# A change to a kernel

A Trainium2 kernel in Tile for eight cores. Each change is traced through the code before it is run; then its result is given, and at the end why.

## The inputs

From the reference program:

~~~python
D_MODEL = 1024
BATCH = 1
SEQ = 256
DEPTH = 1
D_CONV = D_MODEL // 2
CONV_WIDTH = 31
N_RNN_HEADS = 4
RNN_HEAD_DIM = 128
D_RNN = N_RNN_HEADS * RNN_HEAD_DIM
RNN_CHUNK = 64
N_ATT_HEADS = 8
D_LATENT = 128
ATT_HEAD_DIM = 64
D_ATT = N_ATT_HEADS * ATT_HEAD_DIM
N_IDX_HEADS = 4
IDX_HEAD_DIM = 64
TOPK_MAX = 256
Q_BLOCK = 128
N_BUCKETS = 32
MAX_EXACT = N_BUCKETS // 2
MAX_DISTANCE = 128
N_EXPERTS = 32
TOPK_EXPERTS = 4
D_EXPERT = 256
D_SHARED = 256
ROUTE_SCALE = 2.5
MOE_BLOCK = 128
N_BRANCH = 3
DEEPNORM_ALPHA = (2 * DEPTH) ** 0.25
DEEPNORM_BETA = (8 * DEPTH) ** -0.25
LN_EPS = 1e-5
SPLITS = (2 * D_CONV,
          D_RNN, D_RNN, D_RNN, D_RNN,
          N_ATT_HEADS * D_LATENT, D_LATENT,
          N_IDX_HEADS * IDX_HEAD_DIM, IDX_HEAD_DIM, N_IDX_HEADS,
          N_BRANCH * D_MODEL)
N_IN = sum(SPLITS)
kernel_name = "hybrid_conv_hgrn2_dsa_moe_deepnorm"
~~~

The reference program's inputs, by name, type and shape, before any split over the cores:

~~~text
x: bfloat16 [1, 256, 1024]
ln_in_g: bfloat16 [1024]
ln_in_b: bfloat16 [1024]
w_in: bfloat16 [1, 1024, 7620]
b_in: bfloat16 [1, 7620]
conv_dw: bfloat16 [1, 31, 512]
conv_b: bfloat16 [1, 512]
conv_ln_g: bfloat16 [1, 512]
conv_ln_b: bfloat16 [1, 512]
w_conv_proj: bfloat16 [1, 512, 1024]
hgrn_gamma: bfloat16 [1, 512]
hgrn_norm_g: bfloat16 [1, 512]
w_rnn_proj: bfloat16 [1, 512, 1024]
kv_norm_g: bfloat16 [1, 128]
w_uv: bfloat16 [1, 8, 128, 64]
w_att_proj: bfloat16 [1, 512, 1024]
rel_bias: bfloat16 [32, 8]
w_out: bfloat16 [1, 1024, 1024]
ln_mix_g: bfloat16 [1, 1024]
ln_mix_b: bfloat16 [1, 1024]
router_w: bfloat16 [1, 1024, 32]
router_b: bfloat16 [1, 32]
w_expert_gu: bfloat16 [1, 32, 1024, 512]
w_expert_dn: bfloat16 [1, 32, 256, 1024]
w_shared_gu: bfloat16 [1, 1024, 512]
w_shared_dn: bfloat16 [1, 256, 1024]
ln_ffn_g: bfloat16 [1, 1024]
ln_ffn_b: bfloat16 [1, 1024]
~~~

## The kernel

This version passes the check below. Parts that the changes do not touch are left out, as marked.

~~~python
import contextlib
import math
import numpy as np
import concourse.bass as bass
from concourse import mybir
F32 = mybir.dt.float32
F16 = mybir.dt.float16
BF = mybir.dt.bfloat16
AL = mybir.AluOpType
AF = mybir.ActivationFunctionType
AX = mybir.AxisListType
EPS = 1e-5
ALPHA = 2.0 ** 0.25
NEG = -1e30
def input_shard_spec():
    ax = ("core_a", "core_b", "hbm")
    return {
        "x": (None, ax, None),
        "w_expert_gu": (None, ax, None, None),
        "w_expert_dn": (None, ax, None, None),
        "rel_bias": (None, ax),
    }
def _bucket(n):
    nf = np.maximum(n, 1).astype(np.float32)
    large = 16 + (np.log(nf / np.float32(16)) / np.float32(math.log(8.0)) * 16).astype(np.int32)
    return np.where(n < 16, n, np.minimum(large, 31))
def kernel(tc, ins, outs):
    nc = tc.nc
    out = outs[0]
    V, S_, P_, T_ = nc.vector, nc.scalar, nc.gpsimd, nc.tensor
    pid = nc.sync.partition_id()
    pih = pid // 2
    w_in = ins["w_in"][0].rearrange("(k p) n -> p k n", p=128)
    b_in = ins["b_in"][0]
    GR = [list(range(8))]
    TAGS = dict(l1n="ln", l2n="ln", l3n="ln", l1sq="lsq", l2sq="lsq", l3sq="lsq", z1="z", z2="z", m1="fT", m2_="th", pe="gmx", qa="qa", ol="qa",
# ... lines 37 to 78 left out
    NC = 18
# ... lines 80 to 103 left out
    d_row = nc.dram_tensor("d_row", [512], BF)
    with tc.sbuf_pool(name="sb", bufs=1) as sb, tc.psum_pool(name="pp", bufs=8) as pp:
        def ps(dt=F32):
            return pp.tile([128, 512 if dt == F32 else 1024], dt, name="ps", tag="ps")
        def t(name, shape, dt=F32):
            return sb.tile(shape, dt, name=name, tag=TAGS.get(name, name))
        lda = nc.scalar.dma_start
        dep = mybir.DependencyInfo(mybir.DependencyClass.Sync, mybir.DependencyReason.DATA)
        gate = [None]
        def ld(out, in_):
            i = nc.sync.dma_start(out=out, in_=in_)
            if gate[0] is not None:
                tc.add_manual_dep(i.ins, gate[0].ins.name, dep, reason="load window")
            return i
# ... lines 118 to 120 left out
        V.memset(P64[:], 0.0)
        dws = t("dws", [16, 2, 64], BF)
        V.memset(dws[:], 0.0)
        xo = t("xo", [128, 256], BF)
        ld(out=xo[:], in_=ins["x"][0].rearrange("(p i) (q c) -> (i q) p c", i=2, q=4))
        Cb1 = t("Cb1", [128, 368], BF); lda(out=Cb1[:], in_=d_cb1[:, :])
        gb = t("gb", [4, 6, 256], BF)
        def gbload(j, n, f=ld):
            v = ins[n] if len(ins[n].shape) == 1 else ins[n][0]
            f(out=gb[:, j], in_=v.rearrange("(q c) -> q c", q=4))
        B64 = t("B64", [119, 64], BF)
# ... lines 132 to 136 left out
        gbload(0, "ln_in_g", lda)
        Cf = t("Cf", [128, 292]); ld(out=Cf[:], in_=d_cf[:, :])
        def wload(name, off, n):
            w = t(name, [128, 8, n], BF)
            ld(out=w[:], in_=w_in[:, :, bass.ds(off, n)])
            return w
        lp(out=P64[26:34], in_=ins["conv_b"][0].rearrange("(r c) -> r c", c=64))
        wix = t("wix", [128, 8, 452], BF); ld(out=wix[:], in_=w_in[:, :, 4096:4548])
        wrm = t("wrm", [1, 2]); S_.activation(wrm[:], one32[:, 0:2], AF.Tanh)
        I16 = Cb1[:, 0:128].bitcast(F16)
        rep = Cb1[0:4, 128:256]
        ld(out=pcs[:], in_=d_pc[bass.ds(pid, 1)].rearrange("o p c -> (o p) c"))
        wrf = wload("wrf", 1536 + 128 * pih, 128)
        ld(out=P64[34:35, 0:4], in_=b_in[4544:4548].rearrange("(o p) -> o p", o=1))
        for row, n in ((0, "kv_norm_g"), (2, "conv_ln_g"), (10, "conv_ln_b"), (18, "hgrn_norm_g")):
            k = 2 if row == 0 else 8
            ld(out=P64[row:row + k], in_=ins[n][0].rearrange("(r c) -> r c", c=64))
        ld(out=dws[0:15], in_=ins["conv_dw"][0, 0:30, bass.ds(64 * pid, 64)].rearrange("(i j) c -> i j c", j=2))
        ld(out=dws[15:16, 0], in_=ins["conv_dw"][0, 30:31, bass.ds(64 * pid, 64)])
        rbc = t("rbc", [33, 1], BF)
        V.memset(rbc[:], 1.0)
        ld(out=rbc[0:32], in_=ins["rel_bias"][:, :])
        ohs = t("ohs", [33, 512], BF); ld(out=ohs[:], in_=d_oh[:, :])
        cms = pcs[0:32, 4 * NC + 128:]
        Cb2 = t("Cb2", [128, 1152], BF)
        def loads_1():
            wcv = t("wcv", [128, 8, 128], BF)
            ld(out=wcv[:, :, 0:64], in_=w_in[:, :, bass.ds(64 * pid, 64)])
            ld(out=wcv[:, :, 64:128], in_=w_in[:, :, bass.ds(512 + 64 * pid, 64)])
            oth = 256 * pih + 64 - 64 * pid
            wvg = t("wvg", [128, 8, 192], BF)
            ld(out=wvg[:, :, 0:64], in_=w_in[:, :, bass.ds(2048 + 64 * pid, 64)])
            ld(out=wvg[:, :, 64:128], in_=w_in[:, :, bass.ds(2048 + oth, 64)])
            ld(out=wvg[:, :, 128:192], in_=w_in[:, :, bass.ds(2560 + 64 * pid, 64)])
            return wcv, wvg
        def loads_2():
            wuv = t("wuv", [128, 64], BF)
            ld(out=wuv[:], in_=ins["w_uv"][0, bass.ds(pid, 1)].rearrange("o p v -> (o p) v"))
            waq = wload("waq", 3072 + 128 * pid, 128)
            ld(out=Cb2[:], in_=d_cb2[:, :])
            wg = [wload("wg0", 4548 + 128 * pid, 128)]
            return waq, wg, wuv
        def loads_3():
            wcr = t("wcr", [128, 8, 128], BF)
            ld(out=wcr[0:64], in_=ins["w_conv_proj"][0].rearrange("(r p) n -> p r n", p=64)[:, :, bass.ds(128 * pid, 128)])
            ld(out=wcr[64:128], in_=ins["w_rnn_proj"][0].rearrange("(r p) n -> p r n", p=64)[:, :, bass.ds(128 * pid, 128)])
            wat = t("wat", [128, 8, 128], BF)
            for hf in range(2):
                ld(out=wat[64 * hf:64 * hf + 64], in_=ins["w_att_proj"][0].rearrange("(r p) n -> p r n", p=64)[:, :, bass.ds(128 * pid, 128)])
            wo = t("wo", [128, 1024], BF)
            ld(out=wo[:], in_=ins["w_out"][0, bass.ds(128 * pid, 128), :])
            wr = t("wr", [128, 8, 32], BF)
            ld(out=wr[:], in_=ins["router_w"][0].rearrange("(k p) n -> p k n", p=128))
            rbb = t("rbb", [32, 32], BF)
            ld(out=rbb[:], in_=ins["router_b"][0:1, :].broadcast_to([32, 32]))
            return wcr, wat, wo, wr, rbb
        wgu = t("wgu", [128, 4, 8, 512], BF)
# ... lines 194 to 196 left out
        def load_gu(e, js=(0, 1)):
            v = ins["w_expert_gu"][0, e].rearrange("(k p) n -> p k n", p=128)
            for j in js:
                ld(out=wgu[:, e, 4 * j:4 * j + 4], in_=v[:, 4 * j:4 * j + 4])
        def load_dn(e):
            ld(out=wdn[:, e], in_=ins["w_expert_dn"][0, e].rearrange("(k p) n -> p k n", p=128))
        def load_sh():
            v = ins["w_shared_gu"][0].rearrange("(k p) n -> p k n", p=128)
            ld(out=wsg[:, :, 0:32], in_=v[:, :, bass.ds(32 * pid, 32)])
            ld(out=wsg[:, :, 32:64], in_=v[:, :, bass.ds(256 + 32 * pid, 32)])
            ld(out=wsd[:], in_=ins["w_shared_dn"][0, bass.ds(32 * pid, 32), :])
        hTh = t("hTh", [128, 8, 256], F16); hTl = t("hTl", [128, 8, 256], F16)
        pk1 = t("pk1", [128, 8, 2, 32], F16); pkc = t("pkc", [128, 8, 2, 32], F16)
# ... lines 210 to 219 left out
        part = sb.tile([128, 2, 2, 1024], F16, name="part", tag="part")
        mpart = sb.tile([128, 2, 1024], F16, name="mpart", tag="mpart")
        c_half = t("c_half", [128, 32]); V.memset(c_half[:], -0.5)
        onef = t("onef", [128, 128]); V.memset(onef[:], 1.0)
        hlf = t("hlf", [128, 2]); V.memset(hlf[:, 0:1], 0.5); V.memset(hlf[:, 1:2], 1.0)
        eps2 = t("eps2", [1, 3]); V.memset(eps2[:], 0.0); V.memset(eps2[:, 1:2], EPS)
        with tc.collective(replica_groups=GR, shared_outs=[hTh[:], hTl[:], pk1[:], pkc[:], mkT[:], cst[:], crT[:], atT[:], zr[:], h2T[:], grv[:], fin[:], cnr[:]], sems=18) as cc:
            def ag(dst, src, pat, k):
                return cc.remote_dma_broadcast_einops(dst, src, remote_sem=cc.sems[k], repeat=pat)
            gbs = t("gbs", [128, 6, 256])
            def gbcast(j, keep=False):
                q = ps()
                for h in range(2):
                    T_.matmul(q[:, 256 * h:256 * h + 256], lhsT=rep, rhs=gb[:, 2 * j + h], start=True, stop=True)
                if keep:
                    return q[:].rearrange("p (a b) -> p a b", a=2)
                S_.copy(gbs[:, 2 * j:2 * j + 2].rearrange("p a b -> p (a b)"), q[:])
            def warm(n):
                q = ps()
                for _ in range(n):
                    T_.matmul(q[:, 0:256], lhsT=wz[:, 0:128], rhs=wz[:], start=True, stop=True)
            lnp = [None]
            def lnorm(x, j, nm, dst, ssum=None, gbp=None):
                st = t(nm + "st", [128, 3]); m2 = t(nm + "m2", [128, 4])
                if ssum is None:
                    V.tensor_reduce(out=st[:, 0:1], in_=x, axis=AX.X, op=AL.add)
                else:
                    st = ssum
                sqj = t(nm + "sq", [128, 256])
                if j:
                    P_.tensor_scalar(out=st[:, 2:3], in0=st[:, 0:1], scalar1=-1.0, scalar2=None, op0=AL.mult)
                V.scalar_tensor_tensor(out=sqj[:], in0=x, scalar=1.0, in1=x, op0=AL.mult, op1=AL.mult, accum_out=st[:, 1:2])
                if not j:
                    V.tensor_scalar(out=st[:, 2:3], in0=st[:, 0:1], scalar1=-1.0, scalar2=None, op0=AL.mult)
                q = ps()
                T_.matmul(q[:, 0:3], lhsT=one32[:], rhs=eps2[:], start=True, stop=False)
                T_.matmul(q[:, 0:3], lhsT=Cf[:, 0:128], rhs=st[:], start=False, stop=True)
                if j == 0:
                    gbp = gbcast(0, True)
                    warm(6)
                else:
                    gbp = gbs[:, 2 * j:2 * j + 2]
                V.tensor_scalar(out=m2[:, 2:3], in0=q[:, 0:1], scalar1=q[:, 2:3], scalar2=q[:, 1:2], op0=AL.mult, op1=AL.add)
                lnp[0] = P_.tensor_tensor(out=m2[:, 3:4], in0=m2[:, 2:3], in1=c_half[:, 0:1], op=AL.pow)
                n = t(nm + "n", [128, 256])
                V.scalar_tensor_tensor(out=n[:], in0=x, scalar=q[:, 0:1], in1=gbp[:, 0], op0=AL.subtract, op1=AL.mult)
                for d in dst:
                    V.scalar_tensor_tensor(out=d, in0=n[:], scalar=m2[:, 3:4], in1=gbp[:, 1], op0=AL.mult, op1=AL.add)
            sp_ = [None]
            def split(src, hi, lo):
                sp_[0] = S_.copy(hi, src)
                return V.tensor_tensor(out=lo, in0=src, in1=hi, op=AL.subtract)
            last = [None]
            def own_T(hf, hi, nm, pt=False):
                lo = t(nm + "lo", [128, 256], F16)
                V.tensor_tensor(out=lo[:], in0=hf, in1=hi[:], op=AL.subtract)
                res = []
                for x, s in ((hi, "h"), (lo, "l")):
# ... lines 278 to 281 left out
                    for c in range(2):
                        last[0] = (S_.copy if s == "h" or c else V.tensor_copy)(o[:, :, c], q[:, 128 * c:128 * c + 128].rearrange("p (i q t) -> p q t i" if pt else "p (i q t) -> p q i t", i=2, q=4))
                    res.append(o)
                return [r[:].rearrange("p a b c d -> p (a b c d)") for r in res]
            with tc.manual_schedule(engines={mybir.EngineType.PE}):
                warm(11)
                ho = t("ho", [128, 256])
                hohi = t("hohi", [128, 256], F16)
                lnorm(xo[:], 0, "l1", (hohi[:], ho[:]))
                with tc.issue_after(lnp[0].ins):
                    U = t("U", [128, 288], F16); P_.memset(U[:], 0.0)
                    PT = t("PT", [128, 3, 128]); P_.memset(PT[:], 0.0)
                    I32 = t("I32", [128, 128]); P_.tensor_copy(I32[:], I16)
                    MQ = [t(f"MQ{l}", [128, 128 >> l, 2], F16 if l > 2 else F32) for l in range(7)]
                    MK = [t(f"MK{l}", [128, 128 >> l, 2], F16 if l > 2 else F32) for l in range(7)]
                    for l in range(7):
                        P_.memset(MQ[l][:, :, 0:1], 1.0)
                        P_.memset(MK[l][:, :, 1:2], 1.0)
                hoh, hol = own_T(ho[:], hohi, "ho", True)
                i0 = ag(hTh[:], hoh, "R p f -> S p R f", 0)
                i1 = ag(hTl[:], hol, "R p f -> S p R f", 1)
                def own(x, k):
                    return x[:, 32 * k:32 * k + 32]
                def hv(k, lo=False):
                    return (hTl if lo else hTh)[:, :, 32 * k:32 * k + 32]
                def projT(w, both=False):
                    q = ps()
                    xs = (False, True) if both else (False,)
                    n = 0
                    for lo in xs:
                        for k in range(8):
                            T_.matmul(q[:, 0:256], lhsT=w(k), rhs=hv(k, lo), start=(n == 0), stop=(n == 8 * len(xs) - 1)); n += 1
                    return q
                pk = ps()
                pc = ps()[:, 0:32]
                pq = ps()
                pw = ps()[:, 0:4]
                def idx(o, c0, c1):
                    n = 0
                    for x in (hoh, hol):
                        for k in range(8):
                            T_.matmul(o, lhsT=wix[:, k, c0:c1], rhs=own(x, k), start=(n == 0), stop=(n == 15)); n += 1
                q = ps()
                for j in range(2):
                    T_.matmul(q[64 * j:64 * j + 64, 0:NC], lhsT=B64[:], rhs=pcs[0:119, NC * j:NC * j + NC], start=True, stop=True, tile_position=(0, 64 * j))
                bcf = t("bcf", [128, NC]); V.tensor_copy(bcf[:], q[:, 0:NC])
                idx(pk[0:64, 0:32], 384, 448)
                warm(5)
                k1 = t("k1", [128, 2, 32], F16); ck = t("ck", [128, 2, 32], F16)
                kif = t("kif", [128, 32])
                for o_ in (0, 64):
                    V.tensor_scalar(out=kif[o_:o_ + 64], in0=pk[0:64, 0:32], scalar1=bcf[0:64, 10:11], scalar2=None, op0=AL.add)
                V.tensor_copy(k1[:, 0], kif[:])
                k1i = V.tensor_tensor(out=k1[:, 1], in0=kif[:], in1=k1[:, 0], op=AL.subtract)
                i2 = ag(pk1[:].rearrange("p r a b -> p r (a b)"), k1[:].rearrange("p a b -> p (a b)"), "R p f -> S p R f", 2)
                idx(pq[:, 0:32], 128, 256)
                idx(pq[:, 32:64], 256, 384)
                n = 0
                for x in (hoh, hol):
                    for k in range(8):
                        T_.matmul(pw[0:32], lhsT=own(x, k), rhs=wix[:, k, 448:452], start=(n == 0), stop=False); n += 1
                T_.matmul(pw[0:32], lhsT=Cb1[0:35, 336:368], rhs=P64[:, 0:4], start=False, stop=True)
                iw32 = t("iw32", [32, 4]); S_.copy(iw32[:], pw[0:32])
                pw = ps()[:, 0:4]
                idx(pc, 0, 128)
                warm(4)
                with tc.issue_after(k1i.ins):
                    bch = t("bch", [128, NC]); V.tensor_scalar(out=bch[:], in0=bcf[:], scalar1=0.5, scalar2=None, op0=AL.mult)
                    qif = t("qif", [128, 2, 32]); qih = t("qih", [128, 2, 32], F16); qil = t("qil", [128, 2, 32], F16)
                    for m in range(2):
                        V.tensor_scalar(out=qif[:, m], in0=pq[:, 32 * m:32 * m + 32], scalar1=bcf[:, 8 + m:9 + m], scalar2=None, op0=AL.add)
                    gate[0] = split(qif[:], qih[:], qil[:])
                sqc = t("sqc", [128, 32]); rv = t("rv", [128, 2, 32]); cn = t("cn", [128, 32])
                S_.activation(sqc[:], pc, AF.Square, bias=bcf[:, 17:18])
                T_.matmul(pw, lhsT=Cf[0:32, 164:292], rhs=iw32[:], start=True, stop=True)
                iwm = t("iwm", [128, 4]); iwc = t("iwc", [128, 1])
                V.tensor_tensor(out=iwm[:], in0=pw, in1=Cf[:, 160:164], op=AL.mult)
                iwi = V.tensor_reduce(out=iwc[:], in_=iwm[:], axis=AX.X, op=AL.add)
                q = ps()
                for j in range(2):
                    T_.matmul(q[64 * j:64 * j + 64, 0:4], lhsT=P64[:], rhs=pcs[0:35, NC * (2 + j) + 13:NC * (2 + j) + 17], start=True, stop=True, tile_position=(0, 64 * j))
                with tc.issue_after(iwi.ins):
                    bcp = t("bcp", [128, 4]); V.tensor_copy(bcp[:], q[:, 0:4])
                    bph = t("bph", [128, 4]); V.tensor_scalar(out=bph[:], in0=bcp[:], scalar1=0.5, scalar2=None, op0=AL.mult)
                    kvg = bcp[:, 1:2]
                    qsc = t("qsc", [128, 2]); V.tensor_scalar(out=qsc[:, 0:1], in0=kvg, scalar1=-128.0 ** -0.5, scalar2=None, op0=AL.mult)
                    V.tensor_tensor(out=qsc[:, 1:2], in0=qsc[:, 0:1], in1=bcf[:, 0:1], op=AL.mult)
                prs = ps()
                T_.matmul(prs[0:32, 0:1], lhsT=sqc[:], rhs=onef[:, 0:1], start=True, stop=True)
                V.tensor_scalar(out=rv[0:32, 0, 0:1], in0=prs[0:32, 0:1], scalar1=1.0 / 128, scalar2=EPS, op0=AL.mult, op1=AL.add)
                P_.tensor_tensor(out=rv[0:32, 0, 1:2], in0=rv[0:32, 0, 0:1], in1=c_half[0:32, 0:1], op=AL.pow)
                V.tensor_scalar(out=rv[0:32, 1], in0=I32[0:32, 0:32], scalar1=rv[0:32, 0, 1:2], scalar2=None, op0=AL.mult)
                V.tensor_scalar(out=cn[:], in0=pc, scalar1=bcf[:, 17:18], scalar2=None, op0=AL.add)
                wrq = wload("wrq", 1024 + 128 * pih, 128)
                gate[0] = iwi
                wcv, wvg = loads_1()
                cc.wait_inc(cc.sems[0], i0, acquire=[hTh[:]])
                pf = ps()
                for k in range(8):
                    T_.matmul(pf[:, 0:256], lhsT=wrf[:, k], rhs=hv(k), start=(k == 0), stop=False)
                cc.wait_inc(cc.sems[1], i1, acquire=[hTl[:]])
                for k in range(8):
                    T_.matmul(pf[:, 0:256], lhsT=wrf[:, k], rhs=hv(k, True), start=False, stop=(k == 7))
                fT = t("fT", [128, 256]); th = t("th", [128, 256])
                pt32 = part[:].rearrange("p a b c -> p (a b c)").bitcast(F32).rearrange("p (l x) -> p l x", x=256)
                Qf, Kf = pt32[:, 0:4], pt32[:, 4:7]
                zr16 = zr[:].rearrange("p a b c -> p (a b) c")
                Qh, Kh = zr16[:, 0:5], zr16[:, 5:10]
                S_.activation(th[:], pf[:, 0:256], AF.Tanh, bias=bch[:, 2:3], scale=0.5)
                cc.wait_inc(cc.sems[2], i2, acquire=[pk1[:]])
                psc = ps()
                for h in range(4):
                    hs = 64 * (h % 2)
                    for n, (a, b) in enumerate(((qih, 2), (qil, 2), (qih, 3))):
                        T_.matmul(psc[32 * h:32 * h + 32, 0:256], lhsT=a[hs:hs + 64, h // 2], rhs=pk1[hs:hs + 64, :, b - 2, :], start=(n == 0), stop=(n == 2), tile_position=(hs, 32 * h))
                rl = t("rl", [128, 256])
                rli = V.tensor_scalar(out=rl[:], in0=psc[:, 0:256], scalar1=0.0, scalar2=iwc[:, 0:1], op0=AL.max, op1=AL.mult)
                pq_ = ps()
                q = ps()
                for hf in range(2):
                    T_.matmul(q[64 * hf:64 * hf + 64, 0:16], lhsT=dws[:, hf], rhs=Cb1[0:16, 320:336], start=True, stop=True, tile_position=(0, 64 * hf))
                dwT = t("dwT", [128, 16], BF); S_.copy(dwT[:], q[:, 0:16])
                dg = t("dg", [128, 16, 64], BF)
                P_.tensor_tensor(out=dg[:], in0=Cb1[:, 256:320].unsqueeze(1).broadcast_to([128, 16, 64]), in1=dwT[:].unsqueeze(2).broadcast_to([128, 16, 64]), op=AL.mult)
                prb = ps()
                T_.matmul(prb[:, 0:32], lhsT=onef[0:32, :], rhs=rv[0:32, 1], start=True, stop=True)
                cn2 = t("cn2", [128, 32])
                V.tensor_tensor(out=ck[:, 0], in0=cn[:], in1=prb[:, 0:32], op=AL.mult)
                V.tensor_tensor(out=cn2[:], in0=cn[:], in1=prb[:, 0:32], op=AL.mult)
                gate[0] = V.tensor_tensor(out=ck[:, 1], in0=cn2[:], in1=ck[:, 0], op=AL.subtract)
                i17 = ag(pkc[:].rearrange("p r a b -> p r (a b)"), ck[:].rearrange("p a b -> p (a b)"), "R p f -> S p R f", 17)
                q = ps()
                T_.matmul(q[0:1, :], lhsT=rbc[:], rhs=ohs[:], start=True, stop=True)
                rrow = t("rrow", [1, 512], BF); S_.copy(rrow[:], q[0:1, :])
                lda(out=d_row[:].rearrange("(o n) -> o n", o=1), in_=rrow[:])
                HK = t("HK", [128, 256], BF)
                hkap = d_row[0:256].rearrange("(o n) -> o n", o=1).broadcast_to([128, 256])
                hkap = bass.AP(hkap.tensor, hkap.offset, [[1, 128], [1, 256]])
                nc.sync.dma_start(out=HK[:], in_=hkap)
                waq, wg, wuv = loads_2()
                warm(2)
                q = ps()
                T_.matmul(q[0:32, 0:256], lhsT=Cf[:, 128:160], rhs=rl[:], start=True, stop=True)
                for x in (False, True):
                    for k in range(8):
                        T_.matmul(pq_[:, 0:256], lhsT=wrq[:, k], rhs=hv(k, x), start=(k == 0 and not x), stop=(k == 7 and x))
                thv = th[:].rearrange("p (g b) -> p g b", b=2)
                S_.activation(MK[0][:, :, 0], thv[:, :, 1], AF.Identity, bias=hlf[:, 0:1], scale=0.5)
                S_.activation(MQ[0][:, :, 1], thv[:, :, 0], AF.Identity, bias=hlf[:, 0:1], scale=0.5)
                S_.activation(Kf[:, 0], th[:], AF.Identity, bias=hlf[:, 0:1], scale=-0.5)
                S_.activation(fT[:], th[:], AF.Identity, bias=hlf[:, 0:1], scale=0.5)
                sco = t("sco", [32, 256]); wk = [t("wkA", [32, 256]), t("wkB", [32, 256])]
                V.tensor_tensor(out=sco[:], in0=q[0:32, 0:256], in1=cms, op=AL.add)
                cur = sco
                m8 = t("m8", [32, 8, 8])
                for j in range(8):
                    st_ = [V.max(m8[:, j], cur[:]), V.match_replace(out=wk[j % 2][:], in_to_replace=m8[:, j], in_values=cur[:], imm_value=-3e38)]
                    l = j + 1
                    if l < 7:
                        a_ = MQ[l - 1][:, :, 1].rearrange("p (g b) -> p g b", b=2)
                        b_ = MK[l - 1][:, :, 0].rearrange("p (g b) -> p g b", b=2)
                        with tc.issue_after(st_[0].ins):
                            V.tensor_tensor(out=MQ[l][:, :, 1], in0=a_[:, :, 0], in1=b_[:, :, 0], op=AL.mult)
                        with tc.issue_after(st_[1].ins):
                            V.tensor_tensor(out=MK[l][:, :, 0], in0=a_[:, :, 1], in1=b_[:, :, 1], op=AL.mult)
                    cur = wk[j % 2]
                load_gu(0, (0,))
                mk = t("mk", [32, 256], BF)
                V.tensor_tensor(out=rl[0:32], in0=cur[:], in1=sco[:], op=AL.is_equal)
                mki = V.tensor_scalar(out=mk[:], in0=rl[0:32], scalar1=-NEG, scalar2=None, op0=AL.mult)
                S_.activation(Qf[:, 3], pq_[:, 0:256], AF.Identity, bias=bcf[:, 1:2])
                V.scalar_tensor_tensor(out=Qf[:, 0], in0=pq_[:, 0:256], scalar=bcf[:, 1:2], in1=fT[:], op0=AL.add, op1=AL.mult)
                ths = []
                def gates(b, both=False):
                    q = projT(lambda k: wg[b][:, k], both)
                    g_ = t(f"gt{b}", [128, 256])
                    S_.activation(g_[:], q[:, 0:256], AF.Tanh, bias=bch[:, 3 + b:4 + b], scale=0.5)
                    ths.append(g_)
                def lev(x, l):
                    return (Qf if x else Kf)[:, l] if l < 3 else (Qh if x else Kh)[:, l - 3]
                pcv_ = projT(lambda k: wcv[:, k])
                cth = t("cth", [64, 256])
                S_.activation(cth[:], pcv_[64:128, 0:256], AF.Tanh, bias=bch[64:128, 7:8], scale=0.5)
                S_.activation(cth[:], cth[:], AF.Identity, bias=hlf[0:64, 1:2])
                cva = t("cva", [64, 256]); S_.activation(cva[:], pcv_[0:64, 0:256], AF.Identity, bias=bcf[0:64, 6:7])
                P_.tensor_tensor(out=U[0:64, 30:286], in0=cva[:], in1=cth[:], op=AL.mult)
                S_.copy(U[64:128, 29:285], U[0:64, 30:286])
                for l in range(7):
                    h = 1 << l
                    for x in (0, 1):
                        M = (MQ if x else MK)[l][:].rearrange("p g b -> p (g b)").unsqueeze(2).broadcast_to([128, 256 // h, h])
                        P_.tensor_tensor(out=lev(x, l + 1).rearrange("p (g x) -> p g x", x=h), in0=lev(x, l).rearrange("p (g x) -> p g x", x=h), in1=M, op=AL.mult)
                pvt = projT(lambda k: wvg[:, k, 0:128], True)
                vT = t("vT", [128, 256])
                S_.activation(vT[:], pvt[:, 0:256], AF.Identity, bias=bcf[:, 11:12])
                pqa = projT(lambda k: waq[:, k], True)
                qa = t("qa", [128, 256]); qah = t("qah", [128, 256], F16); qal = t("qal", [128, 256], F16)
                S_.activation(qa[:], pqa[:, 0:256], AF.Identity, scale=qsc[:, 0:1], bias=qsc[:, 1:2])
                S_.copy(qah[:], qa[:])
                P_.tensor_tensor(out=qal[:], in0=qa[:], in1=qah[:], op=AL.subtract)
                q = ps()
                for tt in range(2):
                    T_.transpose(q[:, 128 * tt:128 * tt + 128], vT[:, 128 * tt:128 * tt + 128], I32[:])
                v32 = t("v32", [128, 2, 128]); S_.copy(v32[:].rearrange("p a b -> p (a b)"), q[:, 0:256])
                pgt = ps()
                for k in range(8):
                    T_.matmul(pgt[0:64, 0:256], lhsT=wvg[:, k, 128:192], rhs=hv(k), start=(k == 0), stop=(k == 7))
                gth = t("gth", [64, 256]); gg = t("gg", [64, 256])
                S_.activation(gth[:], pgt[0:64, 0:256], AF.Tanh, scale=0.5, bias=bch[0:64, 12:13])
                ggi = S_.activation(gg[:], gth[:], AF.Identity, scale=bcp[0:64, 0:1], bias=bcp[0:64, 0:1])
                w32 = t("w32", [128, 64]); wuh = t("wuh", [128, 2, 64], F16)
                with tc.issue_after(ggi.ins):
                    S_.activation(w32[:], wuv[:], AF.Copy, scale=kvg)
                    S_.copy(wuh[:, 0], w32[:])
                P_.tensor_tensor(out=wuh[:, 1], in0=w32[:], in1=wuh[:, 0], op=AL.subtract)
                cc.wait_inc(cc.sems[17], i17, acquire=[pkc[:]])
                c2 = t("c2", [128, 2, 2, 128], F16)
                q = ps()
                for j in range(2):
                    for s in range(2):
                        for b in range(4):
                            T_.matmul(q[32 * b:32 * b + 32, 256 * j + 128 * s:256 * j + 128 * s + 128], lhsT=pkc[:, 4 * s + b, j, :], rhs=I16, start=True, stop=True, tile_position=(0, 32 * b))
                S_.copy(c2[:].rearrange("p a b c -> p (a b c)"), q[:])
                q = ps(BF)
                for s in range(2):
                    T_.transpose(q[:, 32 * s:32 * s + 32], mk[:, 128 * s:128 * s + 128], Cb2[0:32, 0:32])
                mkp = t("mkp", [128, 64], BF)
                gate[0] = V.tensor_copy(mkp[:], q[:, 0:64])
                i3 = ag(mkT[:, 0], mkp[:, 0:32], "R p f -> S p R f", 3) + ag(mkT[:, 1], mkp[:, 32:64], "R p f -> S p R f", 3)
                wg += [wload(f"wg{b}", 4548 + 1024 * b + 128 * pid, 128) for b in (1, 2)]
                for j, n in ((2, "ln_mix_g"), (3, "ln_mix_b"), (4, "ln_ffn_g"), (5, "ln_ffn_b")):
                    gbload(j, n)
                pcv = ps()
                for tt in range(2):
                    for j in range(16):
                        T_.matmul(pcv[:, 64 * tt:64 * tt + 64], lhsT=U[:, 128 * tt + 2 * j:128 * tt + 2 * j + 128], rhs=dg[:, j], start=(j == 0), stop=False)
                    T_.matmul(pcv[:, 64 * tt:64 * tt + 64], lhsT=pcs[0:35, 4 * NC:4 * NC + 128], rhs=P64[:], start=False, stop=True)
                cvf = t("cvf", [128, 2, 64]); cs = t("cs", [128, 4]); cj = t("cj", [128, 64])
                for tt in range(2):
                    gate[0] = S_.activation(cvf[:, tt], pcv[:, 64 * tt:64 * tt + 64], AF.Copy, accum_out=cs[:, tt:tt + 1])
                    S_.activation(cj[:], pcv[:, 64 * tt:64 * tt + 64], AF.Square, accum_out=cs[:, 2 + tt:3 + tt])
                i4 = ag(cst[:], cs[:], "R p f -> S p R f", 4)
# ... lines 524 to 542 left out
                def mmg(o, kl_, ks, qs, ql_=None, **kw):
                    T_.matmul(o, lhsT=lev(0, kl_)[:, ks], rhs=(Qf[:, 3] if ql_ == "d" else lev(1, kl_))[:, qs], start=True, stop=True, **kw)
                pd = ps()
                for li, l in ((5, 0), (4, 0), (3, 1), (2, 2), (1, 3), (0, 4)):
                    for b in range(8):
                        tl_, bb = b // 4, b % 4
                        sl_ = slice(32 * b, 32 * b + 32)
                        mmg(pd[32 * bb:32 * bb + 32, 64 * li + 32 * tl_:64 * li + 32 * tl_ + 32], l, sl_, sl_, "d" if li == 5 else None, tile_position=(0, 32 * bb))
                mx = t("mx", [128, 6]); pe = t("pe", [128, 384]); pn = t("pn", [128, 384], F16)
                for tt in range(2):
                    o = rng[tt][0]
                    pl = pls[tt]
                    V.tensor_reduce(out=mx[:, tt:tt + 1], in_=pl[:, o], axis=AX.X, op=AL.min)
                    S_.activation(pe[:, o], pl[:, o], AF.Exp, bias=mx[:, tt:tt + 1], scale=-1.0, accum_out=mx[:, 2 + tt:3 + tt])
                    V.reciprocal(mx[:, 4 + tt:5 + tt], mx[:, 2 + tt:3 + tt])
                    V.tensor_scalar(out=pn[:, o], in0=pe[:, o], scalar1=mx[:, 4 + tt:5 + tt], scalar2=None, op0=AL.mult)
                pb = ps()
                for tl_ in range(2):
                    o = 128 * tl_
                    mmg(pb[0:64, o + 64:o + 128], 6, slice(o, o + 64), slice(o + 64, o + 128), tile_position=(0, 0))
                    mmg(pb[0:32, o + 32:o + 64], 5, slice(o, o + 32), slice(o + 32, o + 64), tile_position=(0, 0))
                    mmg(pb[64:96, o + 96:o + 128], 5, slice(o + 64, o + 96), slice(o + 96, o + 128), tile_position=(0, 64))
                mmg(pb[:, 256:384], 7, slice(0, 128), slice(128, 256))
                gmx = t("gmx", [128, 384])
                V.tensor_tensor(out=gmx[:].rearrange("p (l a x) -> p l a x", l=6, a=2), in0=pd[:, 0:384].rearrange("p (l a x) -> p l a x", l=6, a=2), in1=Cb2[:, 320:512].rearrange("p (l x) -> p l x", l=6).unsqueeze(2).broadcast_to([128, 6, 2, 32]), op=AL.mult)
                gr = t("gr", [128, 2, 32])
                V.tensor_reduce(out=gr[:], in_=gmx[:].rearrange("p (l x) -> p x l", l=6), axis=AX.X, op=AL.add)
                for bb in range(4):
                    S_.copy(PT[32 * bb:32 * bb + 32, 0:2, 32 * bb:32 * bb + 32], gr[32 * bb:32 * bb + 32])
                pbv = pb[:, 0:256].rearrange("p (a b) -> p a b", a=2)
                S_.copy(PT[0:64, 0:2, 64:128], pbv[0:64, :, 64:128])
                S_.copy(PT[0:32, 0:2, 32:64], pbv[0:32, :, 32:64])
                S_.copy(PT[64:96, 0:2, 96:128], pbv[64:96, :, 96:128])
                S_.copy(PT[:, 2], pb[:, 256:384])
                crp = t("crp", [128, 256], F16)
                gates(0)
# ... lines 579 to 581 left out
                pT = t("pT", [128, 384], F16)
                S_.copy(pT[:], q[:, 0:384])
                pol = ps()
                for j in range(2):
# ... lines 586 to 593 left out
                cm_ = t("cm_", [128, 12])
                V.tensor_reduce(out=cm_[:, 0:4], in_=cst[:].rearrange("p r f -> p f r"), axis=AX.X, op=AL.add)
                V.tensor_scalar(out=cm_[:, 0:4], in0=cm_[:, 0:4], scalar1=1.0 / 512, scalar2=None, op0=AL.mult)
                V.tensor_tensor(out=cm_[:, 4:6], in0=cm_[:, 0:2], in1=cm_[:, 0:2], op=AL.mult)
                V.scalar_tensor_tensor(out=cm_[:, 6:8], in0=cm_[:, 2:4], scalar=EPS, in1=cm_[:, 4:6], op0=AL.add, op1=AL.subtract)
                P_.tensor_tensor(out=cm_[:, 8:10], in0=cm_[:, 6:8], in1=c_half[:, 0:2], op=AL.pow)
                cn_ = t("cn_", [128, 2, 64], F16)
                q = ps(F16)
# ... lines 602 to 605 left out
                S_.activation(cth2[:], q[0:64, 0:256], AF.Tanh, bias=bph[0:64, 3:4], scale=bph[0:64, 2:3])
                V.tensor_scalar(out=cy[:], in0=q[0:64, 0:256], scalar1=bph[0:64, 2:3], scalar2=bph[0:64, 3:4], op0=AL.mult, op1=AL.add)
                V.scalar_tensor_tensor(out=crp[0:64], in0=cth2[:], scalar=1.0, in1=cy[:], op0=AL.add, op1=AL.mult)
                po = ps()
                T_.matmul(po[:, 0:128], lhsT=PT[:, 0], rhs=v32[:, 0], start=True, stop=True)
# ... lines 611 to 614 left out
                S_.activation(th[:, 128:256], po[:, 128:256], AF.Square, accum_out=rs[:, 1:2])
                V.tensor_scalar(out=rs[:, 2:4], in0=rs[:, 0:2], scalar1=4.0 / 128, scalar2=4.0 * EPS, op0=AL.mult, op1=AL.add)
                P_.tensor_tensor(out=rs[:, 4:6], in0=rs[:, 2:4], in1=c_half[:, 0:2], op=AL.pow)
                ro = t("ro", [128, 2, 64], F16)
                for tt in range(2):
# ... lines 620 to 624 left out
                atp = t("atp", [128, 256], F16)
                S_.copy(atp[0:64], pv[0:64, 0:256])
                gate[0] = V.tensor_tensor(out=atp[64:128], in0=pv[0:64, 0:256], in1=atp[0:64], op=AL.subtract)
                i6 = ag(atT[:], atp[:], "R p f -> S p R f", 6)
                q = ps(F16)
                for tt in range(2):
                    T_.transpose(q[0:64, 128 * tt:128 * tt + 128], ro[:, tt], I16)
                gate[0] = V.tensor_tensor(out=crp[64:128], in0=q[0:64, 0:256], in1=gg[:], op=AL.mult)
                i5 = ag(crT[:], crp[:], "R p f -> S p R f", 5)
                load_gu(1, (1,))
# ... lines 635 to 646 left out
                mg = t("mg", [128, 256]); m1 = t("m1", [128, 256]); m2_ = t("m2_", [128, 256])
                V.scalar_tensor_tensor(out=mg[:], in0=ths[0][:], scalar=1.0, in1=py0[:, 0:256], op0=AL.add, op1=AL.mult)
                V.scalar_tensor_tensor(out=m1[:], in0=ths[1][:], scalar=1.0, in1=py1[:, 0:256], op0=AL.add, op1=AL.mult)
                V.tensor_tensor(out=mg[:], in0=mg[:], in1=m1[:], op=AL.add)
                cc.wait_inc(cc.sems[6], i6, acquire=[atT[:]])
                py2 = ps()
                for r in range(8):
                    T_.matmul(py2[:, 0:256], lhsT=wat[:, r], rhs=atT[:, r], start=(r == 0), stop=(r == 7))
                warm(14)
                mh = t("mh", [128, 256], F16); ml = t("ml", [128, 256], F16)
                mgh = t("mgh", [128, 256])
                sv = "k (s p i) -> k i s p"
                sf = lambda x, i: x.rearrange(sv, s=8, i=2)[:, i]
                for i in range(2):
                    o = slice(128 * i, 128 * i + 128)
                    so = lambda x: x[:, o].rearrange("k (s p) -> k s p", s=8)
                    V.scalar_tensor_tensor(out=so(m2_), in0=sf(ths[2][:], i), scalar=1.0, in1=sf(py2[:, 0:256], i), op0=AL.add, op1=AL.mult)
                    V.tensor_tensor(out=so(mgh), in0=sf(mg[:], i), in1=so(m2_), op=AL.add)
                    S_.copy(mh[:, o], mgh[:, o])
                    V.tensor_tensor(out=ml[:, o], in0=mgh[:, o], in1=mh[:, o], op=AL.subtract)
                for i in range(2):
                    for n in range(2):
# ... lines 669 to 671 left out
                        sl2 = slice(512 * n, 512 * n + 512)
                        S_.copy(part[:, 0, i, sl2], q[:])
                        gate[0] = V.tensor_tensor(out=part[:, 1, i, sl2], in0=q[:], in1=part[:, 0, i, sl2], op=AL.subtract)
                def a2a(dst, src, k):
                    inc = 0
                    for i in range(2):
                        inc += cc.remote_dma_broadcast_einops(dst[64 * i:64 * i + 64], src[:, i], remote_sem=cc.sems[k], rearrange="R (S p) (q c) -> S (q p) R c", sizes=dict(q=4, p=16))
                    return inc
# ... lines 680 to 747 left out
                def h2v(k):
                    return h2T[:, :, 32 * k:32 * k + 32]
# ... lines 750 to 778 left out
                SWT = t("SWT", [128, 2, 2, 128], F16)
# ... lines 780 to 859 left out
~~~

## The check

Each version is built for the chip and then run in the instruction-level simulator with its race detector on. The run must end, and the outputs must be finite and agree with the reference within bounds. A version can fail by a data race, a semaphore race, a deadlock, NaN or inf, wrong values, a read of memory that it has not written, or a refusal by the build. The simulator fills memory that was never written with NaN and refuses most reads of bytes that still belong to an earlier tile. Tile gives a tile its slot at its first write; tiles of one tag take their slots in the order in which the code first writes them, while other ready work may be reordered; a deadlock over slots is found when the kernel is built.

## Change 1, to the kernel above

~~~diff
--- before.py
+++ after.py
@@ -353,27 +353,16 @@
                     gate[0] = split(qif[:], qih[:], qil[:])
                 sqc = t("sqc", [128, 32]); rv = t("rv", [128, 2, 32]); cn = t("cn", [128, 32])
                 S_.activation(sqc[:], pc, AF.Square, bias=bcf[:, 17:18])
-                T_.matmul(pw, lhsT=Cf[0:32, 164:292], rhs=iw32[:], start=True, stop=True)
-                iwm = t("iwm", [128, 4]); iwc = t("iwc", [128, 1])
-                V.tensor_tensor(out=iwm[:], in0=pw, in1=Cf[:, 160:164], op=AL.mult)
-                iwi = V.tensor_reduce(out=iwc[:], in_=iwm[:], axis=AX.X, op=AL.add)
+                wrq = wload("wrq", 1024 + 128 * pih, 128)
                 q = ps()
                 for j in range(2):
                     T_.matmul(q[64 * j:64 * j + 64, 0:4], lhsT=P64[:], rhs=pcs[0:35, NC * (2 + j) + 13:NC * (2 + j) + 17], start=True, stop=True, tile_position=(0, 64 * j))
-                with tc.issue_after(iwi.ins):
+                with tc.issue_after(gate[0].ins):
                     bcp = t("bcp", [128, 4]); V.tensor_copy(bcp[:], q[:, 0:4])
                     bph = t("bph", [128, 4]); V.tensor_scalar(out=bph[:], in0=bcp[:], scalar1=0.5, scalar2=None, op0=AL.mult)
                     kvg = bcp[:, 1:2]
                     qsc = t("qsc", [128, 2]); V.tensor_scalar(out=qsc[:, 0:1], in0=kvg, scalar1=-128.0 ** -0.5, scalar2=None, op0=AL.mult)
                     V.tensor_tensor(out=qsc[:, 1:2], in0=qsc[:, 0:1], in1=bcf[:, 0:1], op=AL.mult)
-                prs = ps()
-                T_.matmul(prs[0:32, 0:1], lhsT=sqc[:], rhs=onef[:, 0:1], start=True, stop=True)
-                V.tensor_scalar(out=rv[0:32, 0, 0:1], in0=prs[0:32, 0:1], scalar1=1.0 / 128, scalar2=EPS, op0=AL.mult, op1=AL.add)
-                P_.tensor_tensor(out=rv[0:32, 0, 1:2], in0=rv[0:32, 0, 0:1], in1=c_half[0:32, 0:1], op=AL.pow)
-                V.tensor_scalar(out=rv[0:32, 1], in0=I32[0:32, 0:32], scalar1=rv[0:32, 0, 1:2], scalar2=None, op0=AL.mult)
-                V.tensor_scalar(out=cn[:], in0=pc, scalar1=bcf[:, 17:18], scalar2=None, op0=AL.add)
-                wrq = wload("wrq", 1024 + 128 * pih, 128)
-                gate[0] = iwi
                 wcv, wvg = loads_1()
                 cc.wait_inc(cc.sems[0], i0, acquire=[hTh[:]])
                 pf = ps()
@@ -388,6 +377,16 @@
                 zr16 = zr[:].rearrange("p a b c -> p (a b) c")
                 Qh, Kh = zr16[:, 0:5], zr16[:, 5:10]
                 S_.activation(th[:], pf[:, 0:256], AF.Tanh, bias=bch[:, 2:3], scale=0.5)
+                T_.matmul(pw, lhsT=Cf[0:32, 164:292], rhs=iw32[:], start=True, stop=True)
+                iwm = t("iwm", [128, 4]); iwc = t("iwc", [128, 1])
+                V.tensor_tensor(out=iwm[:], in0=pw, in1=Cf[:, 160:164], op=AL.mult)
+                iwi = V.tensor_reduce(out=iwc[:], in_=iwm[:], axis=AX.X, op=AL.add)
+                q = ps()
+                for hf in range(2):
+                    T_.matmul(q[64 * hf:64 * hf + 64, 0:16], lhsT=dws[:, hf], rhs=Cb1[0:16, 320:336], start=True, stop=True, tile_position=(0, 64 * hf))
+                dwT = t("dwT", [128, 16], BF); S_.copy(dwT[:], q[:, 0:16])
+                dg = t("dg", [128, 16, 64], BF)
+                P_.tensor_tensor(out=dg[:], in0=Cb1[:, 256:320].unsqueeze(1).broadcast_to([128, 16, 64]), in1=dwT[:].unsqueeze(2).broadcast_to([128, 16, 64]), op=AL.mult)
                 cc.wait_inc(cc.sems[2], i2, acquire=[pk1[:]])
                 psc = ps()
                 for h in range(4):
@@ -397,12 +396,18 @@
                 rl = t("rl", [128, 256])
                 rli = V.tensor_scalar(out=rl[:], in0=psc[:, 0:256], scalar1=0.0, scalar2=iwc[:, 0:1], op0=AL.max, op1=AL.mult)
                 pq_ = ps()
-                q = ps()
-                for hf in range(2):
-                    T_.matmul(q[64 * hf:64 * hf + 64, 0:16], lhsT=dws[:, hf], rhs=Cb1[0:16, 320:336], start=True, stop=True, tile_position=(0, 64 * hf))
-                dwT = t("dwT", [128, 16], BF); S_.copy(dwT[:], q[:, 0:16])
-                dg = t("dg", [128, 16, 64], BF)
-                P_.tensor_tensor(out=dg[:], in0=Cb1[:, 256:320].unsqueeze(1).broadcast_to([128, 16, 64]), in1=dwT[:].unsqueeze(2).broadcast_to([128, 16, 64]), op=AL.mult)
+                prs = ps()
+                T_.matmul(prs[0:32, 0:1], lhsT=sqc[:], rhs=onef[:, 0:1], start=True, stop=True)
+                V.tensor_scalar(out=rv[0:32, 0, 0:1], in0=prs[0:32, 0:1], scalar1=1.0 / 128, scalar2=EPS, op0=AL.mult, op1=AL.add)
+                P_.tensor_tensor(out=rv[0:32, 0, 1:2], in0=rv[0:32, 0, 0:1], in1=c_half[0:32, 0:1], op=AL.pow)
+                V.tensor_scalar(out=rv[0:32, 1], in0=I32[0:32, 0:32], scalar1=rv[0:32, 0, 1:2], scalar2=None, op0=AL.mult)
+                V.tensor_scalar(out=cn[:], in0=pc, scalar1=bcf[:, 17:18], scalar2=None, op0=AL.add)
+                warm(2)
+                q = ps()
+                T_.matmul(q[0:32, 0:256], lhsT=Cf[:, 128:160], rhs=rl[:], start=True, stop=True)
+                for x in (False, True):
+                    for k in range(8):
+                        T_.matmul(pq_[:, 0:256], lhsT=wrq[:, k], rhs=hv(k, x), start=(k == 0 and not x), stop=(k == 7 and x))
                 prb = ps()
                 T_.matmul(prb[:, 0:32], lhsT=onef[0:32, :], rhs=rv[0:32, 1], start=True, stop=True)
                 cn2 = t("cn2", [128, 32])
@@ -419,12 +424,6 @@
                 hkap = bass.AP(hkap.tensor, hkap.offset, [[1, 128], [1, 256]])
                 nc.sync.dma_start(out=HK[:], in_=hkap)
                 waq, wg, wuv = loads_2()
-                warm(2)
-                q = ps()
-                T_.matmul(q[0:32, 0:256], lhsT=Cf[:, 128:160], rhs=rl[:], start=True, stop=True)
-                for x in (False, True):
-                    for k in range(8):
-                        T_.matmul(pq_[:, 0:256], lhsT=wrq[:, k], rhs=hv(k, x), start=(k == 0 and not x), stop=(k == 7 and x))
                 thv = th[:].rearrange("p (g b) -> p g b", b=2)
                 S_.activation(MK[0][:, :, 0], thv[:, :, 1], AF.Identity, bias=hlf[:, 0:1], scale=0.5)
                 S_.activation(MQ[0][:, :, 1], thv[:, :, 0], AF.Identity, bias=hlf[:, 0:1], scale=0.5)
~~~

### Trace

1. Hunks, in order.
 - Hunk 1 takes out the `pw`/`iwm`/`iwc` group and the `prs`/`rv`/`cn` group. It issues `wrq` earlier, hangs the `bcp` block on `gate[0]` instead of `iwi`, and drops `gate[0] = iwi`.
 - Hunk 2 puts the `iwm`/`iwi` group and the `dws`/`dwT`/`dg` group after the `th` activation.
 - Hunk 3 removes `dws` from its old place and inserts `prs`..`cn`, `warm(2)`, the score matmul into a `q = ps()`, and the 16 `pq_` matmuls, all before `prb`.
 - Hunk 4 removes `warm(2)`, the score matmul and the `pq_` matmuls from after `loads_2()`.
 - Touched: PSUM tag `ps` (8 slots), SBUF tiles `iwc`, `rv`, `cn`, `dwT`, `dg`, `rl`, and the load gates. No `cc.sems` index changes.

2. Is `gate[0]` a Vector instruction that exists at the new `issue_after`? It was set by `gate[0] = split(qif[:], qih[:], qil[:])`, and `split` returns `V.tensor_tensor(...)`. The block holds Vector work (`bcp`, `bph`, `qsc`), so the edge is on the same engine and points backwards. `iwi` is no longer named before its new definition. Closed.

3. Loads. `wrq` was issued before `gate[0] = iwi`, so it already depended on the split; that stays. `loads_1()` now also waits on the split rather than on `iwi`. The gate is an extra timing edge, while the data edges of `wcv`, `wvg` and `wrq` to their matmuls come from the tiles. Whether a TAGS entry shares their slots lies in lines left out.

4. Does `iwc` exist before `rli`? The new order is `iwm`, `iwi` writing `iwc`, then the `dws` group, then `psc`, then `rli` with `scalar2=iwc[:, 0:1]`. The writer precedes the reader in code. `iw32` is written well before `T_.matmul(pw, ...)`. Closed by `iwi = V.tensor_reduce(out=iwc[:], ...)`.

5. Is `rv`/`cn` written before `prb`? `rv[0:32, 1]` and `cn` are written in hunk 3 ahead of `T_.matmul(prb[:, 0:32], lhsT=onef[0:32, :], rhs=rv[0:32, 1], ...)` and ahead of `ck`. `sqc` is still made in hunk 1. The operands are unchanged: GpSimd's `pow` takes SBUF `rv` and `c_half`, and PSUM reads stay on Vector, as the Trainium skill's PSUM page requires.

6. Could eight PSUM slots deadlock? First writes from `pc` on: `pc`(0), `warm(4)`(1), bcp `q`(2), `pf`(3), `pw`(4), dws `q`(5), `psc`(6), `prs`(7), `warm(2)`(8). The ninth write could want the slot of `pc`, whose last reader is `cn`. That line stands before `warm(2)` and needs only `pc` and `bcf`. Next come score `q`(9), `pq_`(10), `prb`(11), rrow `q`(12), which could want the slots of 1 to 4. Their readers (`bcp`, `th`, `iwm`; none for the warm tile) are earlier and do not wait on these later matmuls. No cycle shows here.

7. Does each reader of the Python name `q` still get its tile? In hunk 3: `q = ps()` then `T_.matmul(q[0:32, 0:256], lhsT=Cf[:, 128:160], rhs=rl[:], ...)`. Nothing reads that tile before the unchanged lines that follow `i17`: `q = ps()` and `T_.matmul(q[0:1, :], lhsT=rbc[:], rhs=ohs[:], ...)`. The name is now the rrow tile.
 After `loads_2()` and the three-way `S_.activation` group, no other `q = ps()` intervenes, since hunk 4 removed it. Then comes `V.tensor_tensor(out=sco[:], in0=q[0:32, 0:256], in1=cms, op=AL.add)`.

8. What does that read hold? `rbc` is `[33, 1]`, so M = 1 and the rrow matmul writes partition 0, columns 0..511. `sco` asks for partitions 0..31, columns 0..255. Partition 0 would be bias-row values. Partitions 1 and 31 have no write under this tile, so the bytes are unwritten or the slot's former occupant's. The slot's former data covers whatever another tile left, and no line writes those 31 partitions for this tile. This holds on every schedule and every core.

9. Does the order of `pq_` matter? Its 16 matmuls precede `Qf[:, 3]` as before, and `wrq`, `hTh`, `hTl` are acquired earlier. Closed by `cc.wait_inc(cc.sems[1], i1, acquire=[hTl[:]])`. `dg` still precedes its matmuls in `pcv`.

10. Weighing. The moved loads, `iwc`, `rv` and slot order hold on the printed lines. The rebound `q` is certain: the score tile is orphaned and `sco` reads 31 partitions nobody wrote in the rrow tile. That read should be refused before any wrong top-k mask can reach an output, so the forecast is a read of unwritten or foreign bytes, ahead of NaN or wrong values.

Verdict before the run: it reads memory that it has not written, or goes out of bounds (chance of passing: 3 in 100).

### Result

The version read memory that it had not written, or went out of bounds.

~~~text
concourse.bass_interp.WorkerFailure: Worker process crashed during simulation: 1 (exit code 1), 2 (exit code 1), 3 (exit code 1), 4 (exit code 1), 5 (exit code 1), 6 (exit code 1), 7 (exit code 1), 8 (exit code 1)
Worker 1 raised RuntimeError: Attempt to read data for psum tensor ps_497 (id: 24) accessed memory that's potentially conflicting with
- ps_413 (line 107, id: 16)
(The other workers' errors are in this exception's `raised`, and on stderr.)
~~~

## Trying a fix

Step 7 found this fault and step 8 its extent: the read of `ps_497` by `sco` reaches partitions that the one-row `rrow` matmul never wrote, where `ps_413`, an earlier tile of tag `ps`, still owns the bytes. The score tile needs a name that survives the later `q = ps()`.

~~~diff
--- before.py
+++ after.py
@@ -404,6 +404,6 @@
                 V.tensor_scalar(out=cn[:], in0=pc, scalar1=bcf[:, 17:18], scalar2=None, op0=AL.add)
                 warm(2)
-                q = ps()
-                T_.matmul(q[0:32, 0:256], lhsT=Cf[:, 128:160], rhs=rl[:], start=True, stop=True)
+                pss = ps()
+                T_.matmul(pss[0:32, 0:256], lhsT=Cf[:, 128:160], rhs=rl[:], start=True, stop=True)
                 for x in (False, True):
                     for k in range(8):
@@ -431,5 +431,5 @@
                 S_.activation(fT[:], th[:], AF.Identity, bias=hlf[:, 0:1], scale=0.5)
                 sco = t("sco", [32, 256]); wk = [t("wkA", [32, 256]), t("wkB", [32, 256])]
-                V.tensor_tensor(out=sco[:], in0=q[0:32, 0:256], in1=cms, op=AL.add)
+                V.tensor_tensor(out=sco[:], in0=pss[0:32, 0:256], in1=cms, op=AL.add)
                 cur = sco
                 m8 = t("m8", [32, 8, 8])
~~~

`sco` now reads exactly the 32 partitions and 256 columns that the score matmul writes, and `rrow` still reads its own tile. The score tile holds its `ps` slot until that read, across `pq_`, `prb` and the `rrow` tile; these fit the eight slots, and the read waits for none of the later tiles. What remains is a shared SBUF tag in the left-out part of `TAGS` that the moved first writes of `iwm` or `dwT` might upset. A pass is likely. Chance of passing: 87 in 100.

The patched version passed the check.

The run confirms that giving the score tile its own name, `pss`, is enough on the check; the patched version was not run on a chip. The patch cures the fault, adds no ordering edge by hand and keeps every move of the change; `sco` now depends on the score matmul instead of the `rrow` one. It holds one `ps` slot until `sco` has read it. Renaming the `rrow` tile would serve as well. The message names no reader, so the tie of `ps_497` to `sco` rested on the code.

## Why change 1 failed

The rule that decides is the check's: most reads of bytes that a tile has not written, or that still belong to an earlier tile, are refused. Before the change, the score matmul's own `q = ps()` stood after the `rrow` one and protected `sco`.

A chip would be harmed: it would take the bias row as the scores in row 0 of `sco` and stale PSUM for the other 31 rows, giving a wrong top-k mask.

The trace in hindsight. Steps 7 and 8 decided it.

Two details are false. Step 5 says that PSUM reads stay on Vector because the Trainium skill's PSUM page requires it; that page bars GpSimd but lets both Vector and Scalar read PSUM, and `sqc` is itself made by a Scalar read of `pc`. Step 7 speaks of a "three-way `S_.activation` group"; the kernel has four activations there (`MK[0]`, `MQ[0]`, `Kf[:, 0]`, `fT`). Nothing turns on either, since no moved line gives GpSimd a PSUM operand and "no other `q = ps()` intervenes" is right.

Step 3 left the unprinted part of TAGS open; the patched version, which keeps the moved loads and tiles, passed. The failing version was built and reached the simulation, which bears out step 6, since a deadlock over slots is found when the kernel is built.

To carry over. When a block that binds a reused name such as `q` is moved, up or down, follow that name to every later reader and check which tile it now denotes and which partitions that tile's writer covered.
